# Hybrid block: gated convolution, chunked recurrent scan, output projections and feed-forward network

A Trainium2 kernel in Tile, and a series of changes to it. Each change is traced through the code, then its result is given.

The kernel normalises 528 tokens, transposes them to channels, and keeps the result as a rounded part `hhi` and a remainder `hlo`, so that each `gemm` step over 128 input channels is three matmuls accumulated in a PSUM bank. `SCHEDULE` interleaves, per group of 128 channels, the projections, `prep`, the triangular `solve`, the nine-chunk `chain`, `finish`, and the convolution branch with its gates. PSUM is divided into eight banks under the tags "g", "x", "a" and "m" with 3, 2, 2 and 1 slots. After the scan, output projections, a scaled residual with layer norm, a feed-forward network and a last norm follow. Dependencies between engines are tracked per tile access, and slots of a tag pass from one tile to the next when every accessor of the older tile is done.

## The inputs

The reference program's inputs, by name, type and shape:

~~~text
x: float32 [1, 512, 1024]
meta_tokens: float32 [16, 1024]
ln_in_g: float32 [1024]
ln_in_b: float32 [1024]
w_in: float32 [1, 1024, 7456]
b_gate: float32 [1, 2048]
conv_dw: float32 [1, 31, 1024]
conv_dw_b: float32 [1, 1024]
conv_ln_g: float32 [1, 1024]
conv_ln_b: float32 [1, 1024]
w_conv_out: float32 [1, 1024, 1024]
rwkv_mu: float32 [1, 3360]
w0: float32 [1, 1024]
w_decay_up: float32 [1, 64, 1024]
a0: float32 [1, 1024]
a_up: float32 [1, 64, 1024]
g_up: float32 [1, 160, 1024]
k_k: float32 [1, 1024]
k_a: float32 [1, 1024]
r_k: float32 [1, 16, 64]
lnx_g: float32 [1, 1024]
lnx_b: float32 [1, 1024]
w_rwkv_out: float32 [1, 1024, 1024]
w_o: float32 [1, 1024, 1024]
ln1_g: float32 [1, 1024]
ln1_b: float32 [1, 1024]
ffn_up: float32 [1, 1024, 5632]
ffn_dw: float32 [1, 3, 5632]
ffn_down: float32 [1, 2816, 1024]
ln2_g: float32 [1, 1024]
ln2_b: float32 [1, 1024]
~~~

## The kernel

This version passes the check below. Parts that the changes do not touch are left out, as marked.

~~~python
from contextlib import ExitStack, nullcontext
from itertools import chain as chain_
import numpy as np
import concourse.bass as bass
import concourse.tile as tile
from concourse import mybir
from concourse.masks import make_identity
from concourse._compat import with_exitstack
F32 = mybir.dt.float32
F32R = mybir.dt.float32r
AF = mybir.ActivationFunctionType
ALU = mybir.AluOpType
PSUM = bass.MemoryType.PSUM
DRAM = bass.MemoryType.DRAM
P = 128
D = 1024
NK = D // P
SEQ = 512
NMETA = 16
T = SEQ + NMETA
HD = 64
NH = 16
NCH = 9
OFF = 64 - NMETA
DFF = 2816
NF = DFF // P
KC = 31
Q0 = 14
NQ = T - Q0
HALF = ((0, 272), (272, 528))
QH = ((14, 272), (272, 528))
C_RW = 2048
C_R, C_K, C_V = C_RW, C_RW + 1024, C_RW + 2048
C_LORA = C_RW + 3072
C_GA = C_LORA + 288
C_GB = C_GA + 1024
ALPHA = 2.0 ** 0.25
LN_EPS = 1e-5
GN_EPS = 64e-5
EXPM05 = float(np.exp(-0.5))
BACK = 3000
NKEEP = 6
GW = 132
SCHEDULE = ("G0 K0 P0 T0 G1 S01 K1 P1 C0 K2 F0 G2 S12 K3 P2 C1 G3 F1 K4 S23 G4 P3 C2 F2 A S34 K5 P4 C3 F3 G5 S4 A "
            "T5 K6 P5 G6 C4 F4 S56 P6 C5 K7 F5 G7 S67 A A A P7 C6 F6 S7 A A C7 A A N A A A A A A A F7")
@with_exitstack
def hybrid_block(ctx: ExitStack, tc: tile.TileContext, a, out, dbg=None):
    nc = tc.nc
    V, S, G, TE = nc.vector, nc.scalar, nc.gpsimd, nc.tensor
    def dump(name, ap):
        if dbg is not None and name in dbg:
            nc.sync.dma_start(out=dbg[name], in_=ap)
    def pool(stack, name, side, **kw):
        return stack.enter_context(tc.tile_pool(name=name, bufs=1, side=side, reuse_waits="tile", **kw))
    front = tc.high_priority
    def back():
        return tc.high_priority(offset=-BACK)
    def behind(ins, first, why):
        tc.add_manual_dep(ins.ins, first.ins.name, mybir.DependencyInfo(mybir.DependencyClass.NoSync,
                                                                mybir.DependencyReason.DATA), reason=why)
    cp = pool(ctx, "const", "left")
    dr = ctx.enter_context(tc.tile_pool(name="scratch", bufs=1, space=DRAM))
    ctx_w, ctx_h, ctx_ps = ExitStack(), ExitStack(), ExitStack()
    wp = pool(ctx_w, "weights", "left")
    hp = pool(ctx_h, "hpool", "left")
    psp = pool(ctx_ps, "ps", "left", space=PSUM)
    def bank(tag, bufs):
        return psp.tile([P, 512], F32, name="ps_" + tag, tag=tag, bufs=bufs)
    gbank = lambda: bank("g", 3)
    xbank = lambda: bank("x", 2)
    abank = lambda: bank("a", 2)
    mbank = lambda: bank("m", 1)
    ident = cp.tile([P, P], F32, name="ident")
    make_identity(nc, ident)
    eps_ln = cp.tile([P, 1], F32, name="eps_ln")
    G.memset(eps_ln, LN_EPS)
    eps_gn = cp.tile([P, 1], F32, name="eps_gn")
    G.memset(eps_gn, GN_EPS)
    ones_d = cp.tile([P, P], F32, name="ones_d")
    G.memset(ones_d, 1.0 / D)
    bones = cp.tile([P, P], F32, name="bones")
# ... lines 82 to 84 left out
    e2 = cp.tile([P, 2], F32, name="e2")
# ... lines 86 to 88 left out
    cmask = cp.tile([P, P], F32, name="cmask")
# ... lines 90 to 95 left out
    smask = cp.tile([P, NCH, 65], F32, name="smask")
    G.memset(smask, 1.0)
    G.memset(smask[:, :, 0:1], 0.0)
    w0_init = cp.tile([32, 16], F32, name="w0_init")
    V.tensor_tensor(out=w0_init, in0=ident[0:32, 0:16], in1=ident[0:32, 16:32], op=ALU.add)
    prm = cp.tile([P, 128 + 27 + 31 * 8 + 3 * 44], F32, name="prm")
# ... lines 102 to 104 left out
    C_MU, C_BG, C_CW, C_FW = 16, 139, 155, 155 + 248
    hhi = hp.tile([P, NK, T], F32R, name="hhi")
    hlo = hp.tile([P, NK, T], F32R, name="hlo")
    def pcol(c, j=0, n=1):
        return prm[:, c + j:c + j + n]
    def par(name, j):
        return prm[:, col[name] + j:col[name] + j + 1]
    def split(dst_hi, dst_lo, src, hi_engine="s"):
        if hi_engine == "s":
            S.copy(out=dst_hi, in_=src)
        else:
            V.tensor_copy(out=dst_hi, in_=src)
        V.tensor_tensor(out=dst_lo, in0=src, in1=dst_hi.bitcast(F32), op=ALU.subtract)
    def wraw(raw_ap, shape, after=None):
        raw = wp.tile(shape, F32, name="wr", tag="wr", bufs=2)
        load = nc.sync.dma_start(out=raw, in_=raw_ap)
        if after is not None:
            behind(load, after, "weights behind the input")
        return raw
    def wparts(raw, shape, wpool, bufs=2):
        hi = wpool.tile(shape, F32R, name="wh", tag="wh", bufs=bufs)
        lo = wpool.tile(shape, F32R, name="wl", tag="wl", bufs=bufs)
        first = S.copy(out=hi, in_=raw)
        V.tensor_tensor(out=lo, in0=raw, in1=hi.bitcast(F32), op=ALU.subtract)
        return hi, lo, first
    def wsplit(raw_ap, shape, wpool, bufs=2):
        with front():
            return wparts(wraw(raw_ap, shape), shape, wpool or wp, bufs)[:2]
    def wcols(dram, c0):
        return dram[:, c0:c0 + P].rearrange("(k p) n -> p k n", p=P)
    def wload(dram, c0, wpool=None, bufs=2):
        return wsplit(wcols(dram, c0), [P, NK, P], wpool, bufs)
    def gemm(ps, w, xh, xl, sl, nk=NK):
        wh, wl = w
        for k in range(nk):
            TE.matmul(ps, wh[:, k, :], xh(k, sl), start=(k == 0), stop=False)
            TE.matmul(ps, wl[:, k, :], xh(k, sl), start=False, stop=False)
            TE.matmul(ps, wh[:, k, :], xl(k, sl), start=False, stop=(k == nk - 1))
    hh = lambda k, sl: hhi[:, k, sl]
    hl = lambda k, sl: hlo[:, k, sl]
    w_in = a["w_in"][0]
    drv = cp.tile([P, 8 * 7 + 27 + 248 + 16 + 120], F32, name="drv")
    D_NKK, D_HKK, D_HKA, D_FKA, D_HW0, D_HA0 = (8 * i for i in range(6))
    D_OMU, D_HCW, D_HBG, D_SCW = 56, 83, 331, 347
    def dcol(c, j=0, n=1):
        return drv[:, c + j:c + j + n]
    def derive(dst, src, n, mul, add=0.0):
        V.tensor_scalar(out=drv[:, dst:dst + n], in0=prm[:, src:src + n], scalar1=mul, scalar2=add,
                        op0=ALU.mult, op1=ALU.add)
    ctx_a1, ctx_a2 = ExitStack(), ExitStack()
    sp = pool(ctx_a2, "scan", "left")
    c_dr = dr.tile([NK, P, NQ], F32, name="c_dr")
    o_dr = dr.tile([NK, P, NQ], F32, name="o_dr")
    g_dr = dr.tile([2 * NK, P, NQ], F32, name="g_dr")
    ya_dr = dr.tile([NK, P, NQ], F32, name="ya_dr")
    def shifted_half(dst, off, w, mi, hf, rows=P):
        t0, t1 = HALF[hf]
        if hf == 0:
            G.memset(dst[:, 0:off + 1], 0.0)
        pt = gbank()
        n = t1 - t0
        gemm(pt[:, :n], w, hh, hl, slice(t0, t1))
        m = n if t1 < T else n - 1
        with front():
            S.activation(out=dst[:rows, off + t0 + 1:off + t0 + 1 + m], in_=pt[:rows, :m], func=AF.Copy,
# ... lines 170 to 173 left out
    def shifted_gemm(dst, off, w, mi, rows=P):
        for hf in range(2):
            shifted_half(dst, off, w, mi, hf, rows)
    lwp = sp.tile([P, T], F32R, name="lwp")
    lap = sp.tile([P, T], F32R, name="lap")
    lg0h = sp.tile([P, T], F32R, name="lg0h")
    lg0l = sp.tile([P, T], F32R, name="lg0l")
    lg1p = sp.tile([96, T], F32R, name="lg1p")
    ctx_l = ExitStack()
    lp = pool(ctx_l, "lora", "right")
    lx = lp.tile([P, T], F32, name="lx")
    lg0 = lp.tile([P, T], F32, name="lg0")
    lg1 = lp.tile([32, T], F32, name="lg1")
    with tc.tile_pool(name="start", bufs=1, side="right", reuse_waits="tile") as st:
        prow = [st.tile([P, P], F32, name=f"prow{i}") for i in range(6)]
        xt = []
        def load_x(i):
            n = NMETA if i == 0 else P
            x_t = st.tile([P, D], F32, name=f"x_t{i}")
            src = a["meta_tokens"] if i == 0 else a["x"][0, (i - 1) * P:i * P, :]
            xt.append((x_t, n))
            return nc.sync.dma_start(out=x_t[:n], in_=src)
# ... lines 196 to 218 left out
        G.dma_start(out=prow[5][0:44, :], in_=fw[88:132])
        def load_params(i, c0, n):
            pt = mbank()
            TE.transpose(pt[:, 0:n], prow[i][0:n, :], ident[0:n, 0:n])
            V.tensor_copy(out=prm[:, c0:c0 + n], in_=pt[:, 0:n])
        def norm(x_t, n):
            stt = st.tile([P, 2, 6], F32, name="stt", bufs=5)
            for i in range(2):
                V.bn_stats(out=stt[:n, i, :], in_=x_t[:n, 512 * i:512 * i + 512])
            mv = st.tile([P, 2], F32, name="mv", bufs=5)
            V.bn_aggr(out=mv[:n], in_=stt[:n])
            rs = st.tile([P, 1], F32, name="rs", bufs=5)
            root = S.activation(out=rs[:n], in_=mv[:n, 1:2], func=AF.Sqrt, bias=eps_ln[:n])
            V.reciprocal(out=rs[:n], in_=rs[:n])
            V.tensor_scalar(out=x_t[:n], in0=x_t[:n], scalar1=mv[:n, 0:1], scalar2=rs[:n],
                            op0=ALU.subtract, op1=ALU.mult)
            return root
        def to_channels(hf):
            t0, t1 = HALF[hf]
            for c in range(NK):
                pt = gbank()
                cols = 0
                for x_t, n in xt[0:3] if hf == 0 else xt[3:5]:
                    TE.transpose(pt[:, cols:cols + n], x_t[0:n, c * P:(c + 1) * P], ident[0:n, 0:n])
                    cols += n
                hf_t = st.tile([P, 272], F32, name="hf_t", bufs=3)
                S.activation(out=hf_t[:, :cols], in_=pt[:, :cols], func=AF.Identity,
                             scale=prm[:, c:c + 1], bias=prm[:, 8 + c:9 + c])
                split(hhi[:, c, t0:t1], hlo[:, c, t0:t1], hf_t[:, :cols], "s")
# ... lines 248 to 297 left out
    wul = [sp.tile([P, 2, P], F32R, name=f"wul{i}") for i in range(2)]
# ... lines 299 to 301 left out
    def rkv(p):
        k = ra.tile([P, OFF + T], F32, name="k", bufs=2)
        v = ra.tile([P, 64 + OFF + T], F32, name="v", bufs=2)
        r = ra.tile([P, OFF + T], F32, name="r", bufs=2)
        for i, (dst, c, off) in enumerate(((k, C_K, OFF), (v, C_V, OFF + 64), (r, C_R, OFF))):
            shifted_gemm(dst, off, wload(w_in, c + P * p), p + (8, 16, 0)[i])
        return r, k, v
    def prep(p, r, k, v):
        wur = ra.tile([P, 2, P], F32, name="wur", bufs=1)
# ... lines 311 to 313 left out
        wuh = ra.tile([P, 2, P], F32R, name="wuh", bufs=1)
# ... lines 315 to 318 left out
        E = ra.tile([P, NCH, 65], F32, name="E")
        cum = ra.tile([P, NCH, 65], F32, name="cum")
        Ei = ra.tile([P, NCH, 65], F32, name="Ei")
        th = ra.tile([P, OFF + T], F32, name="th")
# ... lines 323 to 347 left out
        lc = sp.tile([P, NCH], F32, name="lc", bufs=2)
        V.tensor_copy(out=lc, in_=E[:, :, 64])
        AR = sp.tile([P, NCH, P], F32, name="AR", bufs=2)
        BK = ra.tile([P, NCH, P], F32, name="BK", bufs=1)
# ... lines 352 to 359 left out
        sq = ra.tile([P, 640], F32, name="sq", tag="tmp", bufs=2)[:, 0:OFF + T]
# ... lines 361 to 363 left out
        rk = ra.tile([P, 640], F32, name="rk", tag="tmp", bufs=2)[:, 0:OFF + T]
# ... lines 365 to 371 left out
        nsc = ra.tile([P, 5, 2], F32, name="nsc", bufs=2)
        V.tensor_scalar(out=nsc[0:66, 0, :], in0=pm[0:66, 0:2], scalar1=1e-24, scalar2=None, op0=ALU.max)
        V.tensor_scalar(out=nsc[:, 1:5, :], in0=pm[:, 2:10].rearrange("p (c h) -> p c h", h=2),
                        scalar1=1e-24, scalar2=None, op0=ALU.max)
        V.reciprocal(out=nsc[0:66, 0, :], in_=nsc[0:66, 0, :])
        V.reciprocal(out=nsc[:, 1:5, :], in_=nsc[:, 1:5, :])
        nsb = ra.tile([P, 640], F32, name="nsb", tag="tmp", bufs=2).rearrange("p (c h n) -> p c h n", h=2, n=HD)
        S.copy(out=nsb[0:66, 0], in_=nsc[0:66, 0, :].unsqueeze(2).broadcast_to([66, 2, HD]))
        S.copy(out=nsb[:, 1:5], in_=nsc[:, 1:5, :].unsqueeze(3).broadcast_to([P, 4, 2, HD]))
        for g0, g1, c0, c1 in ((0, 3, 0, 5), (3, 5, 5, NCH)):
            pt = abank()
            for i in range(g0, g1):
                t0, t1 = toks[i]
                TE.transpose(pt[:, t0 - 64 * c0:t1 - 64 * c0], nsb[0:t1 - t0, i].rearrange("p h n -> p (h n)"),
                             ident[0:t1 - t0, 0:t1 - t0])
            V.tensor_tensor(out=BK[:, c0:c1, 0:64], in0=BK[:, c0:c1, 0:64],
                            in1=pt[:, 0:64 * (c1 - c0)].rearrange("p (c t) -> p c t", t=64), op=ALU.mult)
        bv = sp.tile([P, NQ], F32, name="bv", bufs=2)
        for t0, t1 in QH:
            pt = abank()
            n = t1 - t0
            TE.matmul(pt[:, :n], bones, rk[:, OFF + t0:OFF + t1], start=True, stop=True)
            V.tensor_tensor(out=bv[:, t0 - Q0:t1 - Q0], in0=pt[:, :n], in1=v[:, 64 + OFF + t0:64 + OFF + t1],
                            op=ALU.mult)
        Gt = sp.tile([P, 2, NCH, GW], F32, name="Gt", bufs=2)
        G.memset(Gt.rearrange("p h c (two x) -> p (h c two) x", two=2)[:, :, 64:66], 0.0)
        for c0, c1 in ((0, 1), (1, 5), (5, 9)):
            pts = [abank(), abank()]
            for c in range(c0, c1):
                for h in range(2):
                    o = pts[h][:, P * (c - c0):P * (c - c0 + 1)]
                    TE.matmul(o, BK[64 * h:64 * h + 64, c, :], AR[64 * h:64 * h + 64, c, :], start=True, stop=True)
            for h in range(2):
                V.tensor_tensor(out=Gt[:, h, c0:c1, :].rearrange("p c (two x) -> p c two x", two=2)[:, :, :, 0:64],
                                in0=pts[h][:, 0:P * (c1 - c0)].rearrange("p (c two t) -> p c two t", two=2, t=64),
                                in1=cmask.rearrange("p (two t) -> p two t", two=2).unsqueeze(1).broadcast_to(
                                    [P, c1 - c0, 2, 64]), op=ALU.mult)
        for c in range(1, NCH):
            S.activation(out=AR[:, c, :], in_=AR[:, c, :], func=AF.Copy, scale=lc[:, c - 1:c])
        BT = sp.tile([P, NCH, P], F32, name="BT", bufs=2)
        UV = sp.tile([P, NCH, P], F32, name="UV", bufs=2)
        G.memset(UV[0:64], 0.0)
        for c0, c1 in ((0, 1), (1, 5), (5, 9)):
            pt = abank()
            for c in range(c0, c1):
                TE.transpose(pt[:, P * (c - c0):P * (c - c0 + 1)], BK[:, c, :], ident)
            S.copy(out=BT[:, c0:c1, :], in_=pt[:, 0:P * (c1 - c0)].rearrange("p (c x) -> p c x", x=P))
            pt = abank()
            for c in range(c0, c1):
                TE.transpose(pt[:, P * (c - c0):P * (c - c0 + 1)], v[:, 64 * c:64 * c + P], ident)
            S.copy(out=UV[64:128, c0:c1, :], in_=pt[64:128, 0:P * (c1 - c0)].rearrange("p (c x) -> p c x", x=P))
        return dict(p=p, AR=AR, G=Gt, BT=BT, UV=UV, lc=lc, bv=bv)
    a21 = sp.tile([P, 4, P], F32, name="a21")
    t22 = sp.tile([P, 4, P], F32, name="t22")
    G.memset(a21, 0.0)
    G.memset(t22, 0.0)
    def solve(pr, extra=()):
        Gt = pr["G"]
        dA = dr.tile([2, 16, 32, 32], F32, name="dA", bufs=2)
        dB = dr.tile([16, 32, 32], F32, name="dB", bufs=2)
        dA0 = dr.tile([2, 16, 16], F32, name="dA0", bufs=2)
        dT = dr.tile([2, 16, 32, 32], F32, name="dT", bufs=2)
        dT0 = dr.tile([32, 16], F32, name="dT0", bufs=2)
# ... lines 435 to 441 left out
        L = sp.tile([P, 32, 32], F32, name="L")
        W = sp.tile([P, 8, 32], F32, name="W")
        L0 = sp.tile([32, 16, 16], F32, name="L0")
        W0 = sp.tile([32, 16], F32, name="W0")
        a21s = sp.tile([P, 4, 32], F32, name="a21s", tag="s22", bufs=2)
        for q in range(4):
            nc.sync.dma_start(out=L[32 * q:32 * q + 32].rearrange("p s t -> p (s t)"),
                              in_=dA.rearrange("b c s t -> (b c) (s t)"))
        nc.scalar.dma_start(out=a21s, in_=dB.rearrange("(u i) s t -> (i s) u t", i=4))
        for h in range(2):
            G.dma_start(out=L0[16 * h:16 * h + 16].rearrange("p s t -> p (s t)"),
                        in_=dA0[h].rearrange("s t -> (s t)").unsqueeze(0).broadcast_to([16, 256]))
        for i in range(4):
            S.copy(out=a21[32 * i:32 * i + 32, :, 32 * i:32 * i + 32], in_=a21s[32 * i:32 * i + 32])
# ... lines 456 to 460 left out
        tmp = sp.tile([P, 96], F32, name="stmp")
        def step(s):
            nj, m = s // 4 + 1, 31 - s
            if nj == 1:
                yield V.scalar_tensor_tensor(out=W[:, 0, s + 1:32], in0=L[:, s, s + 1:32], scalar=W[:, 0, s:s + 1],
                                             in1=W[:, 0, s + 1:32], op0=ALU.mult, op1=ALU.add)
                return
            tv = tmp[:, 0:nj * m].rearrange("p (j t) -> p j t", t=m)
            yield V.tensor_tensor(out=tv, in0=L[:, s, s + 1:32].unsqueeze(1).broadcast_to([P, nj, m]),
                                  in1=W[:, 0:nj, s:s + 1].broadcast_to([P, nj, m]), op=ALU.mult)
            yield V.tensor_tensor(out=W[:, 0:nj, s + 1:32], in0=W[:, 0:nj, s + 1:32], in1=tv, op=ALU.add)
        def small():
            for s in range(15):
                yield V.scalar_tensor_tensor(out=W0[:, s + 1:16], in0=L0[:, s, s + 1:16], scalar=W0[:, s:s + 1],
                                             in1=W0[:, s + 1:16], op0=ALU.mult, op1=ALU.add)
        between, prev = chain_(small(), extra), None
        for s in range(31):
            for ins in step(s):
                if prev is not None:
                    behind(ins, prev, "work between dependent steps")
                prev = next(between, None)
        for _ in between:
            pass
        G.dma_start(out=dT0, in_=W0)
        for q in range(4):
            (nc.sync, nc.scalar)[q % 2].dma_start(out=dT.rearrange("b c j t -> (b c) j t")[:, q::4, :],
                                                  in_=W[32 * q:32 * q + 32])
        return dT, dT0
    def merge(pr, dT, dT0):
        Gt = pr["G"]
        blk = [slice(0, 32), slice(32, 64)]
        t11 = sp.tile([P, 4, 32], F32, name="t11")
        t22s = sp.tile([P, 4, 32], F32, name="t22s", tag="s22", bufs=2)
# ... lines 494 to 500 left out
        t11n = sp.tile([P, 4, 32], F32, name="t11n")
# ... lines 502 to 507 left out
        pp = sp.tile([P, 4, 32], F32, name="pp")
        S.copy(out=pp, in_=pt[:, 0:P].rearrange("p (u t) -> p u t", t=32))
        pt = mbank()
        for u in range(4):
            TE.matmul(pt[0:32, P * u:P * u + P], pp[:, u, :], t22[:, u, :], start=True, stop=True)
        S.copy(out=Gt[0:32, :, 1:9, 32:64], in_=pt[0:32, :].rearrange("p (h c t) -> p h c t", h=2, t=32))
    Rz = [sp.tile([P, P], F32, name=f"Rz{i}") for i in range(2)]
    Sb = [sp.tile([P, P], F32, name=f"Sb{i}") for i in range(2)]
    for t_ in Rz + Sb:
        G.memset(t_, 0.0)
    def chain(pr):
        Y = sp.tile([P, 5, P], F32, name="Y", bufs=2)
        G.memset(Y[0:64, 0, :], 0.0)
        mm = lambda o, l, r, start: TE.matmul(o, l, r, start=start, stop=True, skip_group_check=True)
        Gt, UV, lc = pr["G"], pr["UV"], pr["lc"]
        half = [slice(0, 64), slice(64, 128)]
        at = lambda i, h: slice(P * i + 64 * h, P * i + 64 * h + 64)
        def keys(X, c, start):
            for h in range(2):
                mm(X[0:66, at(0, h)], Gt[:, h, c, 0:66], UV[:, c, half[h]], start and h == 0)
        X = xbank()
        keys(X, 0, True)
        for c in range(NCH):
            y0 = 0 if c % 2 == 1 else 64
            yo = Y[y0:y0 + 64, (c + 1) // 2, :]
            if c > 0:
                mm(X[:, 0:P], pr["AR"][:, c, :], Sb[(c - 1) % 2], False)
                keys(X, c, False)
            R = Rz[c % 2]
            S.copy(out=R[0:64, :], in_=X[0:64, 0:P])
            for h in range(2):
                mm(X[0:66, at(1, h)], Gt[:, h, c, 0:66], R[:, half[h]], False)
            S.copy(out=UV[0:64, c, :], in_=X[0:64, P:2 * P])
            if c < NCH - 1:
                Xn = xbank()
                mm(Xn[:, 2 * P:3 * P], pr["BT"][:, c, :], UV[:, c, :], True)
                for h in range(2):
                    o, n = Sb[c % 2][half[h], half[h]], Xn[half[h], at(2, h)]
                    if c == 0:
                        S.copy(out=o, in_=n)
                    else:
                        V.scalar_tensor_tensor(out=o, in0=Sb[(c - 1) % 2][half[h], half[h]],
                                               scalar=lc[half[h], c - 1:c], in1=n, op0=ALU.mult, op1=ALU.add)
            for h in range(2):
                mm(X[:, at(0, h)], Gt[:, h, c, 2:130], UV[:, c, half[h]], c == 0 and h == 0)
            S.copy(out=yo, in_=X[64:128, 0:P])
            X = Xn
        return Y
    def finish(pr, Y):
        p = pr["p"]
        ng = 5 * 2
        yv = Y.rearrange("p s (h n) -> p (s h) n", n=HD)
        bs = sp.tile([P, ng, 2, 3], F32, name="gbs", bufs=2)
        for i in range(ng):
            V.bn_stats(out=bs[:, i].rearrange("p a b -> p (a b)"), in_=yv[:, i, :])
        mv = sp.tile([P, 4, ng], F32, name="gmv", bufs=2)
# ... lines 564 to 579 left out
        gur = sp.tile([P, 2, P], F32, name="gur", bufs=1)
# ... lines 581 to 583 left out
        guh = sp.tile([P, 2, P], F32R, name="guh", bufs=1)
        gul = sp.tile([P, P], F32R, name="gul", bufs=1)
# ... lines 586 to 590 left out
        on = sp.tile([P, NQ], F32, name="on", bufs=2)
# ... lines 592 to 604 left out
    def glu(j):
        w2 = wload(w_in, 1024 + P * j)
        w1 = wload(w_in, P * j)
        cpad = ra.tile([P, 2, (KC - 1 + T) // 2], F32, name="cpad", bufs=3)
# ... lines 609 to 624 left out
    def conv(j, cpad):
        m0, NM, HT = Q0 // 2, NQ // 2, KC // 2
        n0, n1 = NM + HT, NM + HT - 1
        d0 = ra.tile([P, n0], F32, name="cd0", bufs=1)
        d1 = ra.tile([P, n1], F32, name="cd1", bufs=1)
        x0, x1 = cpad[:, 0, m0:], cpad[:, 1, m0:]
        cs_ = ra.tile([P, NM], F32, name="csh", bufs=1)
        ev = ra.tile([P, 2, NM], F32, name="cev", bufs=1)
        acc = ra.tile([P, NQ], F32, name="cacc", bufs=1)
# ... lines 634 to 649 left out
    def gate(j):
        w = wload(w_in, C_GA + P * j)
        gt = sp.tile([P, NQ], F32, name="gt", bufs=2)
        for t0, t1 in QH:
            pt = gbank()
            n = t1 - t0
            gemm(pt[:, :n], w, hh, hl, slice(t0, t1))
            with front():
                S.activation(out=gt[:, t0 - Q0:t1 - Q0], in_=pt[:, :n], func=AF.Tanh, scale=0.5,
                             bias=dcol(D_HBG, j))
        nc.sync.dma_start(out=g_dr[j], in_=gt)
    qsl = [(slice(t0 - Q0, t1 - Q0), t1 - t0) for t0, t1 in QH]
    ctx_b1 = ExitStack()
    def conv_norm():
        rb = pool(ctx_b1, "conv", "right")
        zt = lambda dt, name: rb.tile([P, NQ], dt, name=name, tag="z", bufs=17)
        cs = []
        csum = rb.tile([P, NQ], F32, name="csum")
        for j in range(NK):
            c_t = zt(F32, "c_t")
            nc.sync.dma_start(out=c_t, in_=c_dr[j])
            cs.append(c_t)
            if j == 1:
                V.tensor_tensor(out=csum, in0=cs[0], in1=cs[1], op=ALU.add)
            elif j > 1:
                V.tensor_tensor(out=csum, in0=csum, in1=c_t, op=ALU.add)
        qsum = rb.tile([P, NQ], F32, name="qsum")
        rstd = rb.tile([P, NQ], F32, name="rstd")
        for sl, n in qsl:
            pm = abank()
            TE.matmul(pm[:, :n], ones_d, csum[:, sl], start=True, stop=True)
            for j in range(NK):
                V.tensor_tensor(out=cs[j][:, sl], in0=cs[j][:, sl], in1=pm[:, :n], op=ALU.subtract)
        for j in range(NK):
            sq = qsum if j == 0 else zt(F32, "csq")
            S.activation(out=sq, in_=cs[j], func=AF.Square)
            if j > 0:
                V.tensor_tensor(out=qsum, in0=qsum, in1=sq, op=ALU.add)
        for sl, n in qsl:
            pm = abank()
            TE.matmul(pm[:, :n], ones_d, qsum[:, sl], start=True, stop=True)
            S.activation(out=rstd[:, sl], in_=pm[:, :n], func=AF.Sqrt, bias=eps_ln)
            V.reciprocal(out=rstd[:, sl], in_=rstd[:, sl])
        zh, zl = [], []
        for j in range(NK):
            V.tensor_tensor(out=cs[j], in0=cs[j], in1=rstd, op=ALU.mult)
            S.activation(out=cs[j], in_=cs[j], func=AF.Silu, scale=par("conv_ln_g", j), bias=par("conv_ln_b", j))
            zh.append(zt(F32R, "zh"))
            zl.append(zt(F32R, "zl"))
            split(zh[j], zl[j], cs[j])
        return rb, zh, zl
    raw, prs, solved, ys, cpads = {}, {}, {}, {}, {}
    gates = list(range(16))
    for step in SCHEDULE.split():
        what, p, q = step[0], int(step[1:2] or 0), int(step[2:] or -1)
        if what == "K":
            raw[p] = rkv(p)
        elif what == "P":
            prs[p] = prep(p, *raw.pop(p))
        elif what == "S":
            solved[p] = solve(prs[p], conv(q, cpads.pop(q)) if q >= 0 else ())
        elif what == "C":
            with front():
                merge(prs[p], *solved[p])
                ys[p] = chain(prs[p])
        elif what == "F":
            finish(prs[p], ys.pop(p))
        elif what == "G":
            cpads[p] = glu(p)
        elif what == "T":
            with back():
                for _ in conv(p, cpads.pop(p)):
                    pass
        elif what == "A":
            gate(gates.pop(0))
        elif what == "N":
            ctx_a1.close()
            rb, zh, zl = conv_norm()
    for j in range(NK):
        ga = rb.tile([P, NQ], F32, name="ga", bufs=2)
        nc.sync.dma_start(out=ga, in_=g_dr[j])
        w = wload(a["w_conv_out"][0], P * j)
        for sl, n in qsl:
            pt = gbank()
            gemm(pt[:, :n], w, lambda k, s: zh[k][:, s], lambda k, s: zl[k][:, s], sl)
            with front():
                V.scalar_tensor_tensor(out=ga[:, sl], in0=ga[:, sl], scalar=1.0, in1=pt[:, :n],
                                       op0=ALU.add, op1=ALU.mult)
        nc.sync.dma_start(out=ya_dr[j], in_=ga)
    ctx_b1.close()
    ctx_a2.close()
    ctx_b2, ctx_o = ExitStack(), ExitStack()
    op = pool(ctx_o, "rout", "left")
    mp = pool(ctx_b2, "mix", "right")
    ot = lambda dt, name: op.tile([P, NQ], dt, name=name, tag="ot", bufs=16)
    yt = lambda dt, name: mp.tile([P, NQ], dt, name=name, tag="yt", bufs=16)
    oh, ol, yh, yl = [], [], [], []
    for j in range(NK):
        o_t = op.tile([P, NQ], F32, name="o_t", bufs=2)
        nc.sync.dma_start(out=o_t, in_=o_dr[j])
        oh.append(ot(F32R, "oh"))
        ol.append(ot(F32R, "ol"))
        split(oh[j], ol[j], o_t)
    for j in range(NK):
        gb_ = op.tile([P, NQ], F32, name="gb_", bufs=2)
        nc.sync.dma_start(out=gb_, in_=g_dr[8 + j])
        ya = op.tile([P, NQ], F32, name="ya", bufs=2)
        nc.sync.dma_start(out=ya, in_=ya_dr[j])
        w = wload(a["w_rwkv_out"][0], P * j)
        yh.append(yt(F32R, "yh"))
        yl.append(yt(F32R, "yl"))
        for sl, n in qsl:
            pt = gbank()
            gemm(pt[:, :n], w, lambda k, s: oh[k][:, s], lambda k, s: ol[k][:, s], sl)
            with front():
                V.scalar_tensor_tensor(out=gb_[:, sl], in0=gb_[:, sl], scalar=1.0, in1=pt[:, :n],
                                       op0=ALU.add, op1=ALU.mult)
            V.tensor_tensor(out=ya[:, sl], in0=ya[:, sl], in1=gb_[:, sl], op=ALU.add)
            S.activation(out=yh[j][:, sl], in_=ya[:, sl], func=AF.Copy, scale=0.5)
            V.scalar_tensor_tensor(out=yl[j][:, sl], in0=ya[:, sl], scalar=0.5, in1=yh[j][:, sl].bitcast(F32),
                                   op0=ALU.mult, op1=ALU.subtract)
    ctx_o.close()
    h1h, h1l = hhi[:, :, Q0:T], hlo[:, :, Q0:T]
    ctx_f = ExitStack()
    fw = pool(ctx_f, "upw", "left")
    kept = [wload(a["w_o"][0], P * j, mp, bufs=NKEEP) for j in range(NKEEP)]
    half_tile = lambda name, n, bufs: mp.tile([P, 258], F32, name=name, bufs=bufs)[:, :n]
    for (t0, t1), (sl, n) in zip(QH, qsl):
        pm, pv = abank(), abank()
        xs = []
        s1, s2 = half_tile("s1", n, 1), half_tile("s2", n, 1)
        for j in range(NK):
            w = kept[j] if j < NKEEP else wload(a["w_o"][0], P * j)
            pt = gbank()
            gemm(pt[:, :n], w, lambda k, s: yh[k][:, s], lambda k, s: yl[k][:, s], sl)
            x1 = half_tile("x1", n, 10)
            with front():
                V.scalar_tensor_tensor(out=x1, in0=hlo[:, j, t0:t1].bitcast(F32), scalar=ALPHA,
                                       in1=pt[:, :n], op0=ALU.mult, op1=ALU.add)
                V.scalar_tensor_tensor(out=x1, in0=hhi[:, j, t0:t1].bitcast(F32), scalar=ALPHA,
                                       in1=x1, op0=ALU.mult, op1=ALU.add)
            xs.append(x1)
            if j > 0:
                V.tensor_tensor(out=s1, in0=xs[0] if j == 1 else s1, in1=x1, op=ALU.add)
        TE.matmul(pm[:, :n], ones_d, s1, start=True, stop=True)
        with front():
            for j in range(NK):
                V.tensor_tensor(out=xs[j], in0=xs[j], in1=pm[:, :n], op=ALU.subtract)
                sq = s2 if j == 0 else half_tile("xsq", n, 2)
                S.activation(out=sq, in_=xs[j], func=AF.Square)
                if j > 0:
                    V.tensor_tensor(out=s2, in0=s2, in1=sq, op=ALU.add)
            TE.matmul(pv[:, :n], ones_d, s2, start=True, stop=True)
            rs1 = mp.tile([P, 258], F32, name="rs1")[:, :n]
            S.activation(out=rs1, in_=pv[:, :n], func=AF.Sqrt, bias=eps_ln)
            V.reciprocal(out=rs1, in_=rs1)
            for j in range(NK):
                V.tensor_tensor(out=xs[j], in0=xs[j], in1=rs1, op=ALU.mult)
                S.activation(out=xs[j], in_=xs[j], func=AF.Identity, scale=par("ln1_g", j), bias=par("ln1_b", j))
                split(h1h[:, j, sl], h1l[:, j, sl], xs[j], "s")
    dump("h1", h1h.bitcast(F32))
    fl = ExitStack()
    ctx_b2.close()
    fp = pool(fl, "ffn", "right")
    hidh = fp.tile([P, NF, SEQ], F32R, name="hidh")
    hidl = fp.tile([P, NF, SEQ], F32R, name="hidl")
    res = fp.tile([P, 4, D], F32, name="res")
    ctx_u = ExitStack()
    up = pool(ctx_u, "up", "right")
    def up_block(js):
        us = {}
        ws = [(j, i) for j in js for i in range(2)]
        wt = {x: wload(a["ffn_up"][0], DFF * x[1] + P * x[0], fw if x[1] else wp) for x in ws}
        pu = {x: up.tile([P, NQ], F32, name="pu", bufs=4) for x in ws}
        for sl, n in qsl:
            for x in ws:
                pt = gbank()
                gemm(pt[:, :n], wt[x], lambda k, s: h1h[:, k, s], lambda k, s: h1l[:, k, s], sl)
                with front():
                    S.copy(out=pu[x][:, sl], in_=pt[:, :n])
        for j, i in ws:
            m = NF * i + j
            u = up.tile([P, SEQ], F32, name="u", bufs=3)
# ... lines 833 to 838 left out
            if i == 1:
                S.activation(out=us[1], in_=us[1], func=AF.Silu)
                V.tensor_tensor(out=us[0], in0=us[0], in1=us[1], op=ALU.mult)
                split(hidh[:, j, :], hidl[:, j, :], us[0])
    up_block([0, 1])
    for j in range(2, NF):
        c = j - 2
        if c < NK:
            h1 = up.tile([P, SEQ], F32, name="h1", bufs=2)
            V.tensor_tensor(out=h1, in0=h1h[:, c, 2:NQ].bitcast(F32), in1=h1l[:, c, 2:NQ].bitcast(F32), op=ALU.add)
        up_block([j])
        if c < NK:
            pt = abank()
            for t in range(4):
# ... lines 853 to 858 left out
    g2 = dn.tile([P, D], F32, name="g2")
    b2 = dn.tile([P, D], F32, name="b2")
    nc.scalar.dma_start(out=g2, in_=a["ln2_g"][0].partition_broadcast(P))
    nc.scalar.dma_start(out=b2, in_=a["ln2_b"][0].partition_broadcast(P))
    acc = [[psf.tile([P, 512], F32, name="psf", tag="f", bufs=8) for _ in range(2)] for _ in range(4)]
    wd = [wsplit(a["ffn_down"][0, P * k:P * k + P, :], [P, D], fw if k % 2 else wp) for k in range(NF)]
    def down(k, t, d):
        ts = slice(P * t, P * t + P)
        ds = slice(512 * d, 512 * d + 512)
        TE.matmul(acc[t][d], hidh[:, k, ts], wd[k][0][:, ds], start=(k == 0), stop=False)
        TE.matmul(acc[t][d], hidl[:, k, ts], wd[k][0][:, ds], start=False, stop=False)
        TE.matmul(acc[t][d], hidh[:, k, ts], wd[k][1][:, ds], start=False, stop=(k == NF - 1))
# ... lines 871 to 874 left out
    for t in range(4):
        x2 = dn.tile([P, D], F32, name="x2", bufs=2)
        st2 = dn.tile([P, 2, 6], F32, name="st2", bufs=2)
# ... lines 878 to 884 left out
        mv2 = dn.tile([P, 2], F32, name="mv2", bufs=2)
        V.bn_aggr(out=mv2, in_=st2)
        rs2 = dn.tile([P, 1], F32, name="rs2", bufs=2)
# ... lines 888 to 900 left out
_INS = ["x", "meta_tokens", "ln_in_g", "ln_in_b", "w_in", "b_gate", "conv_dw", "conv_dw_b", "conv_ln_g",
        "conv_ln_b", "w_conv_out", "rwkv_mu", "w0", "w_decay_up", "a0", "a_up", "g_up", "k_k", "k_a", "r_k",
        "lnx_g", "lnx_b", "w_rwkv_out", "w_o", "ln1_g", "ln1_b", "ffn_up", "ffn_dw", "ffn_down", "ln2_g", "ln2_b"]
def kernel(**inputs):
# ... lines 905 to 908 left out
    for name in _INS:
        v = np.ascontiguousarray(inputs[name])
        arrays[f"in_{name}_dram"] = v
        aps[name] = nc.dram_tensor(f"in_{name}_dram", v.shape, mybir.dt.from_np(v.dtype), kind="ExternalInput").ap()
    out = nc.dram_tensor("out_0_dram", (1, SEQ, D), F32, kind="ExternalOutput").ap()
# ... lines 914 to 918 left out
~~~

## The check

Each version is built for the chip and then run in the instruction-level simulator with its race detector on. The run must end, and the outputs must be finite and agree with the reference within bounds. A version can fail by a data race (a PSUM bank conflict among them), a semaphore race, a deadlock, NaN or inf, wrong values, a read of memory that it has not written, or a refusal by the build. The simulator fills memory that was never written with NaN and refuses most reads of bytes that still belong to an earlier tile. Tile gives a tile its slot at its first write; tiles of one tag take their slots in the order in which the code first writes them, while other ready work may be reordered; a deadlock over slots is found when the kernel is built.

## Change 1, to the kernel above

~~~diff
--- before.py
+++ after.py
@@ -461,10 +461,6 @@
         tmp = sp.tile([P, 96], F32, name="stmp")
         def step(s):
             nj, m = s // 4 + 1, 31 - s
-            if nj == 1:
-                yield V.scalar_tensor_tensor(out=W[:, 0, s + 1:32], in0=L[:, s, s + 1:32], scalar=W[:, 0, s:s + 1],
-                                             in1=W[:, 0, s + 1:32], op0=ALU.mult, op1=ALU.add)
-                return
             tv = tmp[:, 0:nj * m].rearrange("p (j t) -> p j t", t=m)
             yield V.tensor_tensor(out=tv, in0=L[:, s, s + 1:32].unsqueeze(1).broadcast_to([P, nj, m]),
                                   in1=W[:, 0:nj, s:s + 1].broadcast_to([P, nj, m]), op=ALU.mult)
~~~

The change removes the single-instruction path that `step` took when `nj == 1`, so the first four steps of the solve also form their product in `tmp` and add it to `W`. Two things are to be checked: whether the `tmp` view and the broadcast of `W[:, 0:nj, s:s + 1]` give the same update at `nj == 1`, and whether the instructions drawn from `between` keep a valid order.

`tmp` is `[P, 96]`. For `s` from 0 to 3, `nj` is 1 and `m` runs from 31 to 28, so `tmp[:, 0:nj * m]` takes at most 31 columns and the rearrange gives `[P, 1, m]`. `in0` is row `s` of `L` from `s + 1`, and `W[:, 0:1, s:s + 1]` repeats one value per partition over `m`. That product is the one the removed `scalar_tensor_tensor` formed with its scalar, and the second instruction adds it to `W[:, 0:1, s + 1:32]`. Column `s`, which is read, lies outside the columns written.

`for ins in step(s)` now meets 31 × 2 = 62 instructions. Each is emitted before `next(between, None)` emits the filler after it, so `behind(ins, prev, ...)` only names an instruction already written, and no edge points forward. `small()` yields 15 instructions on `W0` and `L0`, apart from `tmp` and `W`. Once `between` is empty, `prev` is `None` and no edge is added.

The add reads `tmp`, and the next multiply reads `W`, so tracked accesses order each pair.

Verdict: it passes the check.

Result: the version passed the check.

## Change 2, to the kernel above

~~~diff
--- before.py
+++ after.py
@@ -1,5 +1,5 @@
 from contextlib import ExitStack, nullcontext
-from itertools import chain as chain_
+from itertools import chain as chain_, cycle
 import numpy as np
 import concourse.bass as bass
 import concourse.tile as tile
@@ -140,6 +140,14 @@
             TE.matmul(ps, wh[:, k, :], xh(k, sl), start=(k == 0), stop=False)
             TE.matmul(ps, wl[:, k, :], xh(k, sl), start=False, stop=False)
             TE.matmul(ps, wh[:, k, :], xl(k, sl), start=False, stop=(k == nk - 1))
+    def gemms(jobs, xh, xl, nk=NK):
+        for k in range(nk):
+            for ps, (wh, wl), sl in jobs:
+                TE.matmul(ps, wh[:, k, :], xh(k, sl), start=(k == 0), stop=False)
+                TE.matmul(ps, wl[:, k, :], xh(k, sl), start=False, stop=False)
+                TE.matmul(ps, wh[:, k, :], xl(k, sl), start=False, stop=(k == nk - 1))
+    turn = cycle((gbank, xbank, gbank, xbank, gbank))
+    obank = lambda: next(turn)()
     hh = lambda k, sl: hhi[:, k, sl]
     hl = lambda k, sl: hlo[:, k, sl]
     w_in = a["w_in"][0]
@@ -728,10 +736,20 @@
     for j in range(NK):
         ga = rb.tile([P, NQ], F32, name="ga", bufs=2)
         nc.sync.dma_start(out=ga, in_=g_dr[j])
-        w = wload(a["w_conv_out"][0], P * j)
-        for sl, n in qsl:
-            pt = gbank()
-            gemm(pt[:, :n], w, lambda k, s: zh[k][:, s], lambda k, s: zl[k][:, s], sl)
+        if j < 2:
+            if j == 0:
+                first = [wload(a["w_conv_out"][0], P * i) for i in range(2)]
+                banks = [[obank()[:, :n] for sl, n in qsl] for i in range(2)]
+                gemms([(banks[i][x], first[i], qsl[x][0]) for i in range(2) for x in range(2)],
+                      lambda k, s: zh[k][:, s], lambda k, s: zl[k][:, s])
+        else:
+            w = wload(a["w_conv_out"][0], P * j)
+        for x, (sl, n) in enumerate(qsl):
+            if j < 2:
+                pt = banks[j][x]
+            else:
+                pt = obank()
+                gemm(pt[:, :n], w, lambda k, s: zh[k][:, s], lambda k, s: zl[k][:, s], sl)
             with front():
                 V.scalar_tensor_tensor(out=ga[:, sl], in0=ga[:, sl], scalar=1.0, in1=pt[:, :n],
                                        op0=ALU.add, op1=ALU.mult)
@@ -745,22 +763,31 @@
     yt = lambda dt, name: mp.tile([P, NQ], dt, name=name, tag="yt", bufs=16)
     oh, ol, yh, yl = [], [], [], []
     for j in range(NK):
-        o_t = op.tile([P, NQ], F32, name="o_t", bufs=2)
-        nc.sync.dma_start(out=o_t, in_=o_dr[j])
         oh.append(ot(F32R, "oh"))
         ol.append(ot(F32R, "ol"))
-        split(oh[j], ol[j], o_t)
+        nc.sync.dma_start(out=ol[j].bitcast(F32), in_=o_dr[j])
+        split(oh[j], ol[j], ol[j].bitcast(F32))
     for j in range(NK):
         gb_ = op.tile([P, NQ], F32, name="gb_", bufs=2)
         nc.sync.dma_start(out=gb_, in_=g_dr[8 + j])
         ya = op.tile([P, NQ], F32, name="ya", bufs=2)
         nc.sync.dma_start(out=ya, in_=ya_dr[j])
-        w = wload(a["w_rwkv_out"][0], P * j)
+        if j < 2:
+            if j == 0:
+                first = [wload(a["w_rwkv_out"][0], P * i) for i in range(2)]
+                banks = [[obank()[:, :n] for sl, n in qsl] for i in range(2)]
+                gemms([(banks[i][x], first[i], qsl[x][0]) for i in range(2) for x in range(2)],
+                      lambda k, s: oh[k][:, s], lambda k, s: ol[k][:, s])
+        else:
+            w = wload(a["w_rwkv_out"][0], P * j)
         yh.append(yt(F32R, "yh"))
         yl.append(yt(F32R, "yl"))
-        for sl, n in qsl:
-            pt = gbank()
-            gemm(pt[:, :n], w, lambda k, s: oh[k][:, s], lambda k, s: ol[k][:, s], sl)
+        for x, (sl, n) in enumerate(qsl):
+            if j < 2:
+                pt = banks[j][x]
+            else:
+                pt = obank()
+                gemm(pt[:, :n], w, lambda k, s: oh[k][:, s], lambda k, s: ol[k][:, s], sl)
             with front():
                 V.scalar_tensor_tensor(out=gb_[:, sl], in0=gb_[:, sl], scalar=1.0, in1=pt[:, :n],
                                        op0=ALU.add, op1=ALU.mult)
@@ -780,14 +807,12 @@
         s1, s2 = half_tile("s1", n, 1), half_tile("s2", n, 1)
         for j in range(NK):
             w = kept[j] if j < NKEEP else wload(a["w_o"][0], P * j)
-            pt = gbank()
+            pt = obank()
             gemm(pt[:, :n], w, lambda k, s: yh[k][:, s], lambda k, s: yl[k][:, s], sl)
             x1 = half_tile("x1", n, 10)
             with front():
                 V.scalar_tensor_tensor(out=x1, in0=hlo[:, j, t0:t1].bitcast(F32), scalar=ALPHA,
                                        in1=pt[:, :n], op0=ALU.mult, op1=ALU.add)
-                V.scalar_tensor_tensor(out=x1, in0=hhi[:, j, t0:t1].bitcast(F32), scalar=ALPHA,
-                                       in1=x1, op0=ALU.mult, op1=ALU.add)
             xs.append(x1)
             if j > 0:
                 V.tensor_tensor(out=s1, in0=xs[0] if j == 1 else s1, in1=x1, op=ALU.add)
@@ -821,10 +846,12 @@
         ws = [(j, i) for j in js for i in range(2)]
         wt = {x: wload(a["ffn_up"][0], DFF * x[1] + P * x[0], fw if x[1] else wp) for x in ws}
         pu = {x: up.tile([P, NQ], F32, name="pu", bufs=4) for x in ws}
-        for sl, n in qsl:
-            for x in ws:
-                pt = gbank()
-                gemm(pt[:, :n], wt[x], lambda k, s: h1h[:, k, s], lambda k, s: h1l[:, k, s], sl)
+        for i_, (sl, n) in enumerate(qsl):
+            pts = [obank() for x in ws]
+            jobs = [(pt[:, :n], wt[x], sl) for pt, x in zip(pts, ws)]
+            for some in [jobs] if i_ else [[job] for job in jobs]:
+                gemms(some, lambda k, s: h1h[:, k, s], lambda k, s: h1l[:, k, s])
+            for pt, x in zip(pts, ws):
                 with front():
                     S.copy(out=pu[x][:, sl], in_=pt[:, :n])
         for j, i in ws:
~~~

The change interleaves several matmul groups over the "g" and "x" banks, loads `o_dr` straight into `ol` and splits it in place, and forms the residual `x1` with one instruction. Two things are to be checked: whether `split` reads the loaded values of `ol` before overwriting them, and whether `x1` holds `ALPHA` times the sum of `hhi` and `hlo` plus the matmul result.

The DMA fills all of `ol[j].bitcast(F32)` from `o_dr[j]`. In `split`, `S.copy` reads those bytes and writes `oh[j]`; then `V.tensor_tensor` reads the same bytes and `oh[j]` and writes the difference over `ol[j]`. The copy waits for the load. The subtraction reads `oh[j]`, so it starts after the copy has finished reading `ol[j]`, and it replaces each element only with a value made from that element. The first place holds.

`to_channels` fills `hhi` and `hlo` through the same `split`: `hhi` receives the rounded copy of the normalised input, and `hlo` receives only `src` minus that copy. The residual therefore needs both. The change keeps `in0=hlo[:, j, t0:t1].bitcast(F32), scalar=ALPHA` with `in1=pt[:, :n]` and deletes the instruction that added `ALPHA` times `hhi`.

`x1` is now the projection plus `ALPHA` times a rounding remainder. The block input is missing from it for all eight `j` and both halves, the norm that follows is taken over those sums, and `h1h` and `h1l` carry wrong finite values into the feed-forward network and the output.

Verdict: it gives wrong values.

Result: the version gave wrong values.

~~~text
output 0 (1, 512, 1024): relative error 5.643e-01 (under 2e-2 is asked for); farthest at (0, 472, 617): 6.849949836730957 for -1.6572322845458984
~~~

## Change 3, to the kernel above

~~~diff
--- before.py
+++ after.py
@@ -406,8 +406,8 @@
                                 in0=pts[h][:, 0:P * (c1 - c0)].rearrange("p (c two t) -> p c two t", two=2, t=64),
                                 in1=cmask.rearrange("p (two t) -> p two t", two=2).unsqueeze(1).broadcast_to(
                                     [P, c1 - c0, 2, 64]), op=ALU.mult)
-        for c in range(1, NCH):
-            S.activation(out=AR[:, c, :], in_=AR[:, c, :], func=AF.Copy, scale=lc[:, c - 1:c])
+        G.tensor_tensor(out=AR[:, 1:NCH, :], in0=AR[:, 1:NCH, :],
+                        in1=lc[:, 0:NCH - 1].unsqueeze(2).broadcast_to([P, NCH - 1, P]), op=ALU.mult)
         BT = sp.tile([P, NCH, P], F32, name="BT", bufs=2)
         UV = sp.tile([P, NCH, P], F32, name="UV", bufs=2)
         G.memset(UV[0:64], 0.0)
~~~

The change replaces the eight ScalarE activations that scale `AR` by `lc` with one GpSimd `tensor_tensor` over chunks 1 to 8. Two things are to be checked: whether the broadcast of `lc[:, 0:NCH - 1]` pairs each chunk `c` of `AR` with column `c - 1`, and whether the in-place write falls after the score matmuls' reads of `AR` and before those in `chain`.

`AR[:, 1:NCH, :]` is eight chunks of 128 columns, and `lc[:, 0:NCH - 1]` is eight columns. `unsqueeze(2)` and the broadcast to `[P, NCH - 1, P]` repeat column `i` over the 128 columns of position `i`. Position `i` of the `AR` view is chunk `i + 1`, so chunk `c` meets column `c - 1`, the `lc[:, c - 1:c]` of the removed loop. Chunk 0 is left unscaled, as it was. Both tiles come from `sp`, in SBUF, where GpSimd may read and write.

The score matmuls read `AR[64 * h:64 * h + 64, c, :]` for all nine chunks, and they stand earlier in `prep`. The GpSimd write to those bytes is a tracked write after read, so it waits for TensorE to finish with them. Input and output name the same elements, and each product depends only on its own element and on `lc`, which the instruction does not write.

`chain` reads `pr["AR"][:, c, :]` only for `c > 0`. Each such matmul is a tracked read after this single write, so it sees the completed, scaled chunk.

Verdict: it passes the check.

Result: the version passed the check.

## Change 4, to the kernel above

~~~diff
--- before.py
+++ after.py
@@ -1,5 +1,5 @@
 from contextlib import ExitStack, nullcontext
-from itertools import chain as chain_
+from itertools import chain as chain_, cycle
 import numpy as np
 import concourse.bass as bass
 import concourse.tile as tile
@@ -140,6 +140,14 @@
             TE.matmul(ps, wh[:, k, :], xh(k, sl), start=(k == 0), stop=False)
             TE.matmul(ps, wl[:, k, :], xh(k, sl), start=False, stop=False)
             TE.matmul(ps, wh[:, k, :], xl(k, sl), start=False, stop=(k == nk - 1))
+    def gemms(jobs, xh, xl, nk=NK):
+        for k in range(nk):
+            for ps, (wh, wl), sl in jobs:
+                TE.matmul(ps, wh[:, k, :], xh(k, sl), start=(k == 0), stop=False)
+                TE.matmul(ps, wl[:, k, :], xh(k, sl), start=False, stop=False)
+                TE.matmul(ps, wh[:, k, :], xl(k, sl), start=False, stop=(k == nk - 1))
+    turn = cycle((gbank, xbank, gbank, xbank, gbank))
+    obank = lambda: next(turn)()
     hh = lambda k, sl: hhi[:, k, sl]
     hl = lambda k, sl: hlo[:, k, sl]
     w_in = a["w_in"][0]
@@ -728,10 +736,20 @@
     for j in range(NK):
         ga = rb.tile([P, NQ], F32, name="ga", bufs=2)
         nc.sync.dma_start(out=ga, in_=g_dr[j])
-        w = wload(a["w_conv_out"][0], P * j)
-        for sl, n in qsl:
-            pt = gbank()
-            gemm(pt[:, :n], w, lambda k, s: zh[k][:, s], lambda k, s: zl[k][:, s], sl)
+        if j < 2:
+            if j == 0:
+                first = [wload(a["w_conv_out"][0], P * i) for i in range(2)]
+                banks = [[obank()[:, :n] for sl, n in qsl] for i in range(2)]
+                gemms([(banks[i][x], first[i], qsl[x][0]) for i in range(2) for x in range(2)],
+                      lambda k, s: zh[k][:, s], lambda k, s: zl[k][:, s])
+        else:
+            w = wload(a["w_conv_out"][0], P * j)
+        for x, (sl, n) in enumerate(qsl):
+            if j < 2:
+                pt = banks[j][x]
+            else:
+                pt = obank()
+                gemm(pt[:, :n], w, lambda k, s: zh[k][:, s], lambda k, s: zl[k][:, s], sl)
             with front():
                 V.scalar_tensor_tensor(out=ga[:, sl], in0=ga[:, sl], scalar=1.0, in1=pt[:, :n],
                                        op0=ALU.add, op1=ALU.mult)
@@ -741,26 +759,38 @@
     ctx_b2, ctx_o = ExitStack(), ExitStack()
     op = pool(ctx_o, "rout", "left")
     mp = pool(ctx_b2, "mix", "right")
-    ot = lambda dt, name: op.tile([P, NQ], dt, name=name, tag="ot", bufs=16)
+    ot = lambda dt, name: op.tile([P, NQ], dt, name=name, tag="ot", bufs=17)
     yt = lambda dt, name: mp.tile([P, NQ], dt, name=name, tag="yt", bufs=16)
     oh, ol, yh, yl = [], [], [], []
+    o_ts = []
     for j in range(NK):
-        o_t = op.tile([P, NQ], F32, name="o_t", bufs=2)
-        nc.sync.dma_start(out=o_t, in_=o_dr[j])
+        o_ts.append(ot(F32, "o_t"))
+        nc.sync.dma_start(out=o_ts[j], in_=o_dr[j])
+    for j in range(NK):
         oh.append(ot(F32R, "oh"))
         ol.append(ot(F32R, "ol"))
-        split(oh[j], ol[j], o_t)
+        split(oh[j], ol[j], o_ts[j])
     for j in range(NK):
         gb_ = op.tile([P, NQ], F32, name="gb_", bufs=2)
         nc.sync.dma_start(out=gb_, in_=g_dr[8 + j])
         ya = op.tile([P, NQ], F32, name="ya", bufs=2)
         nc.sync.dma_start(out=ya, in_=ya_dr[j])
-        w = wload(a["w_rwkv_out"][0], P * j)
+        if j < 2:
+            if j == 0:
+                first = [wload(a["w_rwkv_out"][0], P * i) for i in range(2)]
+                banks = [[obank()[:, :n] for sl, n in qsl] for i in range(2)]
+                gemms([(banks[i][x], first[i], qsl[x][0]) for i in range(2) for x in range(2)],
+                      lambda k, s: oh[k][:, s], lambda k, s: ol[k][:, s])
+        else:
+            w = wload(a["w_rwkv_out"][0], P * j)
         yh.append(yt(F32R, "yh"))
         yl.append(yt(F32R, "yl"))
-        for sl, n in qsl:
-            pt = gbank()
-            gemm(pt[:, :n], w, lambda k, s: oh[k][:, s], lambda k, s: ol[k][:, s], sl)
+        for x, (sl, n) in enumerate(qsl):
+            if j < 2:
+                pt = banks[j][x]
+            else:
+                pt = obank()
+                gemm(pt[:, :n], w, lambda k, s: oh[k][:, s], lambda k, s: ol[k][:, s], sl)
             with front():
                 V.scalar_tensor_tensor(out=gb_[:, sl], in0=gb_[:, sl], scalar=1.0, in1=pt[:, :n],
                                        op0=ALU.add, op1=ALU.mult)
@@ -780,14 +810,12 @@
         s1, s2 = half_tile("s1", n, 1), half_tile("s2", n, 1)
         for j in range(NK):
             w = kept[j] if j < NKEEP else wload(a["w_o"][0], P * j)
-            pt = gbank()
+            pt = obank()
+            x1 = half_tile("x1", n, 12)
+            V.tensor_tensor(out=x1, in0=hhi[:, j, t0:t1].bitcast(F32), in1=hlo[:, j, t0:t1].bitcast(F32), op=ALU.add)
             gemm(pt[:, :n], w, lambda k, s: yh[k][:, s], lambda k, s: yl[k][:, s], sl)
-            x1 = half_tile("x1", n, 10)
             with front():
-                V.scalar_tensor_tensor(out=x1, in0=hlo[:, j, t0:t1].bitcast(F32), scalar=ALPHA,
-                                       in1=pt[:, :n], op0=ALU.mult, op1=ALU.add)
-                V.scalar_tensor_tensor(out=x1, in0=hhi[:, j, t0:t1].bitcast(F32), scalar=ALPHA,
-                                       in1=x1, op0=ALU.mult, op1=ALU.add)
+                V.scalar_tensor_tensor(out=x1, in0=x1, scalar=ALPHA, in1=pt[:, :n], op0=ALU.mult, op1=ALU.add)
             xs.append(x1)
             if j > 0:
                 V.tensor_tensor(out=s1, in0=xs[0] if j == 1 else s1, in1=x1, op=ALU.add)
@@ -821,10 +849,12 @@
         ws = [(j, i) for j in js for i in range(2)]
         wt = {x: wload(a["ffn_up"][0], DFF * x[1] + P * x[0], fw if x[1] else wp) for x in ws}
         pu = {x: up.tile([P, NQ], F32, name="pu", bufs=4) for x in ws}
-        for sl, n in qsl:
-            for x in ws:
-                pt = gbank()
-                gemm(pt[:, :n], wt[x], lambda k, s: h1h[:, k, s], lambda k, s: h1l[:, k, s], sl)
+        for i_, (sl, n) in enumerate(qsl):
+            pts = [obank() for x in ws]
+            jobs = [(pt[:, :n], wt[x], sl) for pt, x in zip(pts, ws)]
+            for some in [jobs] if i_ else [[job] for job in jobs]:
+                gemms(some, lambda k, s: h1h[:, k, s], lambda k, s: h1l[:, k, s])
+            for pt, x in zip(pts, ws):
                 with front():
                     S.copy(out=pu[x][:, sl], in_=pt[:, :n])
         for j, i in ws:
~~~

The change interleaves matmul groups over the "g" and "x" banks, loads all `o_ts` ahead of their splits under tag "ot", and sums `hhi` and `hlo` into `x1` before its matmuls. Two things are to be checked: whether 17 "ot" slots cover the overlapping lifetimes of `o_ts`, `oh` and `ol`, and whether the banks `obank` hands out together never exceed their tags' slots.

Tag "ot" is written first by eight loads into `o_ts`, then by `oh[j]` and `ol[j]` for each `j`, 24 tiles in all. `split` number `j` is the last use of `o_ts[j]`. When `ol[j]` takes its slot, 8 + 2(j + 1) tiles have been started and `o_ts[0]` to `o_ts[j - 1]` can be released by earlier splits, which leaves 10 + j live. At `j = 7` that is 17: the sixteen `oh` and `ol` tiles and `o_ts[7]`. No split waits for a slot that a later one must free.

`turn` repeats g, x, g, x, g. The most banks held together is four, in the two projection starts and in `up_block([0, 1])`. Any four consecutive draws omit one of the five, so they hold at most three "g" and two "x", which are the tags' slots.

Each group has its own 2 KiB bank. By the Trainium skill, "PSUM — Partial Sum Buffer", a starting matmul clears written-bits only in its own bank, so `gemms` may interleave groups. `x1` sums `hhi` and `hlo` before `split` overwrites those columns.

Verdict: it passes the check.

Result: the version passed the check.

## Change 5, on top of change 4

~~~diff
--- before.py
+++ after.py
@@ -42,7 +42,7 @@
 NKEEP = 6
 GW = 132
 SCHEDULE = ("G0 K0 P0 T0 G1 S01 K1 P1 C0 K2 F0 G2 S12 K3 P2 C1 G3 F1 K4 S23 G4 P3 C2 F2 A S34 K5 P4 C3 F3 G5 S4 A "
-            "T5 K6 P5 G6 C4 F4 S56 P6 C5 K7 F5 G7 S67 A A A P7 C6 F6 S7 A A C7 A A N A A A A A A A F7")
+            "T5 K6 P5 G6 C4 F4 S56 P6 C5 K7 F5 G7 S67 A A A P7 C6 F6 S7 A A C7 A A N A A A A H A A A F7")
 @with_exitstack
 def hybrid_block(ctx: ExitStack, tc: tile.TileContext, a, out, dbg=None):
     nc = tc.nc
@@ -134,10 +134,13 @@
         return dram[:, c0:c0 + P].rearrange("(k p) n -> p k n", p=P)
     def wload(dram, c0, wpool=None, bufs=2):
         return wsplit(wcols(dram, c0), [P, NK, P], wpool, bufs)
+    hold = []
     def gemm(ps, w, xh, xl, sl, nk=NK):
         wh, wl = w
         for k in range(nk):
-            TE.matmul(ps, wh[:, k, :], xh(k, sl), start=(k == 0), stop=False)
+            first = TE.matmul(ps, wh[:, k, :], xh(k, sl), start=(k == 0), stop=False)
+            if k == 0 and hold:
+                behind(first, hold[-1], "work kept for the norm's waits")
             TE.matmul(ps, wl[:, k, :], xh(k, sl), start=False, stop=False)
             TE.matmul(ps, wh[:, k, :], xl(k, sl), start=False, stop=(k == nk - 1))
     def gemms(jobs, xh, xl, nk=NK):
@@ -146,8 +149,9 @@
                 TE.matmul(ps, wh[:, k, :], xh(k, sl), start=(k == 0), stop=False)
                 TE.matmul(ps, wl[:, k, :], xh(k, sl), start=False, stop=False)
                 TE.matmul(ps, wh[:, k, :], xl(k, sl), start=False, stop=(k == nk - 1))
-    turn = cycle((gbank, xbank, gbank, xbank, gbank))
+    turn, turn_a = cycle((gbank, xbank, gbank, xbank, gbank)), cycle((gbank, abank, gbank, abank, gbank))
     obank = lambda: next(turn)()
+    cbank = lambda: next(turn_a)()
     hh = lambda k, sl: hhi[:, k, sl]
     hl = lambda k, sl: hlo[:, k, sl]
     w_in = a["w_in"][0]
@@ -403,13 +407,21 @@
                             op=ALU.mult)
         Gt = sp.tile([P, 2, NCH, GW], F32, name="Gt", bufs=2)
         G.memset(Gt.rearrange("p h c (two x) -> p (h c two) x", two=2)[:, :, 64:66], 0.0)
-        for c0, c1 in ((0, 1), (1, 5), (5, 9)):
-            pts = [abank(), abank()]
-            for c in range(c0, c1):
-                for h in range(2):
-                    o = pts[h][:, P * (c - c0):P * (c - c0 + 1)]
-                    TE.matmul(o, BK[64 * h:64 * h + 64, c, :], AR[64 * h:64 * h + 64, c, :], start=True, stop=True)
-            for h in range(2):
+        parts = ((0, 1), (1, 5), (5, 9))
+        score_banks = {}
+        for i, (c0, c1) in enumerate(parts):
+            pts = score_banks[i] = [gbank(), mbank()] if i == 0 else [abank(), abank()]
+            with front():
+                for c in range(c0, c1):
+                    for h in range(2):
+                        o = pts[h][:, P * (c - c0):P * (c - c0 + 1)]
+                        TE.matmul(o, BK[64 * h:64 * h + 64, c, :], AR[64 * h:64 * h + 64, c, :], start=True,
+                                  stop=True)
+            if i == 0:
+                continue
+            for i_, h in ((0, 0), (0, 1), (1, 0), (1, 1)) if i == 1 else ((2, 0), (2, 1)):
+                c0, c1 = parts[i_]
+                pts = score_banks[i_]
                 V.tensor_tensor(out=Gt[:, h, c0:c1, :].rearrange("p c (two x) -> p c two x", two=2)[:, :, :, 0:64],
                                 in0=pts[h][:, 0:P * (c1 - c0)].rearrange("p (c two t) -> p c two t", two=2, t=64),
                                 in1=cmask.rearrange("p (two t) -> p two t", two=2).unsqueeze(1).broadcast_to(
@@ -540,7 +552,6 @@
             yo = Y[y0:y0 + 64, (c + 1) // 2, :]
             if c > 0:
                 mm(X[:, 0:P], pr["AR"][:, c, :], Sb[(c - 1) % 2], False)
-                keys(X, c, False)
             R = Rz[c % 2]
             S.copy(out=R[0:64, :], in_=X[0:64, 0:P])
             for h in range(2):
@@ -685,7 +696,7 @@
         rstd = rb.tile([P, NQ], F32, name="rstd")
         for sl, n in qsl:
             pm = abank()
-            TE.matmul(pm[:, :n], ones_d, csum[:, sl], start=True, stop=True)
+            mean = TE.matmul(pm[:, :n], ones_d, csum[:, sl], start=True, stop=True)
             for j in range(NK):
                 V.tensor_tensor(out=cs[j][:, sl], in0=cs[j][:, sl], in1=pm[:, :n], op=ALU.subtract)
         for j in range(NK):
@@ -705,7 +716,7 @@
             zh.append(zt(F32R, "zh"))
             zl.append(zt(F32R, "zl"))
             split(zh[j], zl[j], cs[j])
-        return rb, zh, zl
+        return rb, zh, zl, mean
     raw, prs, solved, ys, cpads = {}, {}, {}, {}, {}
     gates = list(range(16))
     for step in SCHEDULE.split():
@@ -732,14 +743,17 @@
             gate(gates.pop(0))
         elif what == "N":
             ctx_a1.close()
-            rb, zh, zl = conv_norm()
+            rb, zh, zl, mean = conv_norm()
+        elif what == "H":
+            hold.append(mean)
+    hold.clear()
     for j in range(NK):
         ga = rb.tile([P, NQ], F32, name="ga", bufs=2)
         nc.sync.dma_start(out=ga, in_=g_dr[j])
         if j < 2:
             if j == 0:
                 first = [wload(a["w_conv_out"][0], P * i) for i in range(2)]
-                banks = [[obank()[:, :n] for sl, n in qsl] for i in range(2)]
+                banks = [[cbank()[:, :n] for sl, n in qsl] for i in range(2)]
                 gemms([(banks[i][x], first[i], qsl[x][0]) for i in range(2) for x in range(2)],
                       lambda k, s: zh[k][:, s], lambda k, s: zl[k][:, s])
         else:
@@ -748,7 +762,7 @@
             if j < 2:
                 pt = banks[j][x]
             else:
-                pt = obank()
+                pt = cbank()
                 gemm(pt[:, :n], w, lambda k, s: zh[k][:, s], lambda k, s: zl[k][:, s], sl)
             with front():
                 V.scalar_tensor_tensor(out=ga[:, sl], in0=ga[:, sl], scalar=1.0, in1=pt[:, :n],
~~~

The change moves the first score part to other banks and masks it later, orders late gate matmuls behind the norm's `mean`, alternates "g" and "a" banks, and drops the per-chunk `keys` call in `chain`. Two things are to be checked: whether `score_banks[0]` stays intact until masked into `Gt`, and whether `X` receives every contribution chunk `c` needs before being copied to `R`.

`score_banks[0]` is one "g" bank for `h = 0` and the "m" bank for `h = 1`. Its two matmuls write columns 0 to 127 of each. The next part takes only "a" banks, and at `i == 1` the pairs `(0, 0)` and `(0, 1)` mask part 0 with `c0, c1 = parts[i_]`. Neither bank can pass to a later tile until those masks have read it, so the first place holds.

In `chain`, `keys` multiplies `Gt[:, h, c, 0:66]` by `UV[:, c, half[h]]`. At that moment `UV[64:128, c]` holds the transposed `v` and `UV[0:64, c]` is zero, so it adds the chunk's own values to the right-hand side. Chunk 0 still gets this from `keys(X, 0, True)`.

For `c` from 1 to 8, `X` is the former `Xn`. Its starting matmul wrote columns `2 * P` to `3 * P`, so columns 0 to 127 hold only the `AR` by `Sb` product when copied to `R`. `UV[0:64, c]` is computed from that `R`, and it feeds both the output `Y` and, through `BT`, the next `Sb`. Eight of nine chunks carry wrong values forward.

Verdict: it gives wrong values.

Result: the version gave wrong values.

~~~text
output 0 (1, 512, 1024): relative error 1.739e-01 (under 2e-2 is asked for); farthest at (0, 445, 730): -1.4655303955078125 for 1.4305962324142456
~~~

## Change 6, on top of change 4

~~~diff
--- before.py
+++ after.py
@@ -769,7 +769,8 @@
     for j in range(NK):
         oh.append(ot(F32R, "oh"))
         ol.append(ot(F32R, "ol"))
-        split(oh[j], ol[j], o_ts[j])
+        nc.sync.dma_start(out=ol[j].bitcast(F32), in_=o_dr[j])
+        split(oh[j], ol[j], ol[j].bitcast(F32))
     for j in range(NK):
         gb_ = op.tile([P, NQ], F32, name="gb_", bufs=2)
         nc.sync.dma_start(out=gb_, in_=g_dr[8 + j])
~~~

The change loads `o_dr[j]` into `ol[j]` and splits it there in place, while the earlier loads into `o_ts` remain. Two things are to be checked: whether the 17 "ot" slots still serve `o_ts`, `oh` and `ol` in their new order of first writes and releases, and whether both instructions of `split` see the loaded values of `ol[j]` before its bytes are replaced.

Tag "ot" has 17 slots. Its first writes are the eight loads into `o_ts`, then for each `j` the load into `ol[j]` and the copy into `oh[j]`: 24 tiles. No instruction reads `o_ts` now, so each of its tiles can be released when its own load completes. The first 17 tiles are the eight `o_ts`, four pairs of `ol` and `oh`, and `ol[4]`. The remaining seven need slots that seven of the `o_ts` tiles give back, and each such release waits for nothing but a DMA. Sixteen `oh` and `ol` tiles and one `o_ts` tile fit in the 17.

`split` first runs `S.copy` from `ol[j].bitcast(F32)` to `oh[j]`, which waits for the load of `ol[j]`. `V.tensor_tensor` reads `oh[j]`, so it waits for that copy, and the copy's read of `ol[j]` is over.

The subtraction has both inputs and its output at matching positions, and it writes each element from that same element of `ol[j]`. `ol[j]` ends as the loaded value minus `oh[j]`, written as F32R before the projection matmuls read it.

Verdict: it passes the check.

Result: the version passed the check.
